# A change to a kernel

A Trainium2 kernel in Tile for eight cores. Each change is traced through the code before it is run; then its result is given, and at the end why.

## The inputs

From the reference program:

~~~python
D_MODEL = 1024
BATCH = 1
SEQ = 1024
DEPTH = 1
GRID_W = 64
CTX_LEN = 256
D_MIX = D_MODEL
D_CONV = D_MIX // 2
CONV_HEADS = 8
CONV_HEAD_DIM = D_CONV // CONV_HEADS
D_CONV_H = (CONV_HEADS // 2) * CONV_HEAD_DIM
D_SSM = D_MIX - D_CONV
SSM_GROUP = 16
SSM_GROUPS = D_SSM // SSM_GROUP
SSM_STATE = 64
D_IN = 3 * D_CONV + D_SSM
D_FF = 2816
N_MOD = 9
EPS = 1e-6
DT_MIN = 1e-3
DT_MAX = 1e-1
kernel_name = "hymba_style_conv_s5_macaron_dit_block"
_drawn_inputs = setup_float32
def setup_float32(seed: int = 0) -> dict:
    key = jax.random.key(0)
    ks = iter(jax.random.split(key, 40))
    f32 = jnp.float32
    def nrm(shape, scale):
        return scale * jax.random.normal(next(ks), shape, f32)
    def gain(shape):
        return 1.0 + nrm(shape, 0.05)
    L = DEPTH
    G, P, H = SSM_GROUPS, SSM_STATE, SSM_GROUP
    return {
        'x': nrm((BATCH, SEQ, D_MODEL), 1.0),
        'c': nrm((BATCH, D_MODEL), 1.0),
        'ctx': nrm((BATCH, CTX_LEN, D_MODEL), 1.0),
        'c_ctx': nrm((D_MODEL,), 1.0),
        'w_ada': nrm((L, D_MODEL, N_MOD * D_MODEL), 0.5 * D_MODEL ** -0.5),
        'b_ada': nrm((L, N_MOD * D_MODEL), 0.02),
        'ffn1_g_pre': gain((L, D_MODEL)),
        'ffn1_g_post': gain((L, D_MODEL)),
        'ffn1_w_gu': nrm((L, D_MODEL, 2 * D_FF), D_MODEL ** -0.5),
        'ffn1_w_down': nrm((L, D_FF, D_MODEL), D_FF ** -0.5),
        'mix_g_pre': gain((L, D_MODEL)),
        'mix_g_post': gain((L, D_MODEL)),
        'w_in': nrm((L, D_MODEL, D_IN), D_MODEL ** -0.5),
        'conv_w': nrm((L, 3, D_CONV), 3 ** -0.5),
        'ssm_lam_re': -0.5 + nrm((L, 2, G, P), 0.01),
        'ssm_lam_im': math.pi * jnp.arange(P, dtype=f32) + nrm((L, 2, G, P), 0.01),
        'ssm_log_dt': jax.random.uniform(next(ks), (L, 2, G), f32, math.log(DT_MIN), math.log(DT_MAX)),
        'ssm_b_re': nrm((L, 2, G, P, H), H ** -0.5),
        'ssm_b_im': nrm((L, 2, G, P, H), H ** -0.5),
        'ssm_c_re': nrm((L, 2, G, H, P), 0.5),
        'ssm_c_im': nrm((L, 2, G, H, P), 0.5),
        'ssm_d': nrm((L, D_SSM), 0.5),
        'w_glu': nrm((L, D_SSM, D_SSM), D_SSM ** -0.5),
        'b_glu': nrm((L, D_SSM), 0.02),
        'w_out': nrm((L, D_MIX, D_MODEL), D_MIX ** -0.5),
        'ffn2_g_pre': gain((L, D_MODEL)),
        'ffn2_g_post': gain((L, D_MODEL)),
        'ffn2_w_gu': nrm((L, D_MODEL, 2 * D_FF), D_MODEL ** -0.5),
        'ffn2_w_down': nrm((L, D_FF, D_MODEL), D_FF ** -0.5),
    }
def setup_float32(seed=0):
    import zlib
    import numpy as np
    out = dict(_drawn_inputs(seed))
    spreads = {}
    factors = {'ctx': 173.64,
     'c_ctx': 41.032,
     'ffn1_g_pre': 4.784,
     'ffn1_g_post': 6.721,
     'mix_g_post': 3.53,
     'ssm_lam_re': 200.0,
     'b_glu': 55.137,
     'ffn2_g_pre': 5.712,
     'ffn2_g_post': 7.574,
     'w_glu': 2.683,
     'ssm_lam_im': 3.648,
     'ssm_log_dt': 4.189,
     'ssm_b_re': 4.015,
     'ssm_b_im': 3.853,
     'ssm_c_re': 4.018,
     'ssm_c_im': 4.025}
    for name, (base, spread) in spreads.items():
        noise = np.random.default_rng([zlib.crc32(name.encode()), seed]).standard_normal(out[name].shape)
        drawn = base * np.exp(spread * noise) if base else spread * noise
        out[name] = jnp.asarray(drawn.astype(out[name].dtype))
    for name, factor in factors.items():
        out[name] = (out[name] * factor).astype(out[name].dtype)
    return out
def setup_inputs():
    return {k: jnp.asarray(v).astype(jnp.bfloat16) for k, v in setup_float32(0).items()}
~~~

## The kernel

This version passes the check below. Parts that the changes do not touch are left out, as marked.

~~~python
import math
import concourse.bass as bass
from concourse import mybir
from concourse.replica_groups import get_hbm_peer
BF = mybir.dt.bfloat16
F32 = mybir.dt.float32
I32 = mybir.dt.int32
AF = mybir.ActivationFunctionType
ALU = mybir.AluOpType
POOL = mybir.EngineType.Pool
P = 128
GROUPS = [list(range(8))]
EPS = 1e-6
# ... lines 14 to 16 left out
NX, NC = 128, 32
NT = NX + NC
# ... lines 19 to 36 left out
class Kernel:
    def __init__(self, tc, ins, outs, pool, psum):
        self.tc, self.nc, self.ins, self.out = tc, tc.nc, ins, outs[0]
        self.pool, self.psum = pool, psum
        self.flip = 0
    def sb(self, shape, dtype, name, tag=None, bufs=1):
        if tag is None:
            return self.pool.tile(shape, dtype, name=name)
        return self.pool.tile(shape, dtype, name=name, tag=tag, bufs=bufs)
    def ps(self, shape, dtype, tag):
        return self.psum.tile(shape, dtype, name="ps_" + tag, tag=tag)
    def exchange(self, out, src, kind, pattern):
        with self.tc.collective(replica_groups=GROUPS, shared_outs=[out], sems=1) as cc:
            inc = cc.remote_dma_broadcast_einops(out, src, remote_sem=cc.sems[0], **{kind: pattern})
            cc.wait_inc(cc.sems[0], inc, acquire=[out])
    def to_peer(self, pairs, stream):
        tc = self.tc
        with tc.collective(replica_groups=GROUPS, shared_outs=[o for o, _ in pairs], sems=len(pairs), stream=stream) as cc:
            for arm in tc.SwitchCoreId([POOL], n=128):
                peer = get_hbm_peer(arm.pa)
                for (o, src), sem in zip(pairs, cc.sems):
                    cc.remote_dma(o, src, remote_sem=sem, pid=peer.peer_pid, routing_id=peer.peer_routing_id, dma_engine_mask=peer.peer_dma_mask)
            for (o, _), sem in zip(pairs, cc.sems):
                cc.wait_inc(sem, 16, acquire=[o])
    def rsqrt(self, v, shape, name, out=None):
        nc = self.nc
        y = self.sb(shape, F32, name + "_y")[:]
        t = self.sb(shape, F32, name + "_t")[:]
        nc.vector.tensor_scalar(out=y.bitcast(I32), in0=v.bitcast(I32), scalar1=1, scalar2=None, op0=ALU.arith_shift_right)
        nc.vector.tensor_scalar(out=y.bitcast(I32), in0=y.bitcast(I32), scalar1=-1.0, scalar2=float(0x5F3759DF), op0=ALU.mult, op1=ALU.add)
        for _ in range(2):
            nc.vector.scalar_tensor_tensor(out=t, in0=y, scalar=-0.5, in1=y, op0=ALU.mult, op1=ALU.mult)
            nc.vector.tensor_tensor(out=t, in0=t, in1=v, op=ALU.mult)
            nc.vector.scalar_tensor_tensor(out=y, in0=t, scalar=1.5, in1=y, op0=ALU.add, op1=ALU.mult)
        return y
    def evac(self, out, in_):
        self.flip ^= 1
        if self.flip:
            self.nc.scalar.copy(out=out, in_=in_)
        else:
            self.nc.vector.tensor_copy(out=out, in_=in_)
    def rms_scale(self, out, sums):
        t = self.sb([P, NT], F32, "rms", "rms", 2)[:, 0 : out.shape[-1]]
        self.nc.scalar.activation(out=t, in_=sums, func=AF.Sqrt, scale=1.0 / 1024.0, bias=self.eps[:])
        with self.nc.allow_low_precision(reason="the scale multiplies bf16 activations"):
            self.nc.vector.reciprocal(out=out, in_=t)
# ... lines 83 to 96 stand in the diff
    def load_down(self, name, after=None):
        src = self.ins[name][0].rearrange("(f p) c -> p f c", p=P)
        tiles = []
        for i, (a, b) in enumerate(((0, 6), (6, 11))):
            w = self.sb([P, b - a, 1024], BF, name + str(i), "wd%d" % i)
            if i == 0:
                self.hold(w[0:1, 0, 0:1], after)
# ... lines 104 to 115 stand in the diff
            pg = self.ps([P, m], F32, "g")
            for k in range(8):
                nc.tensor.matmul(pg[:], lhsT=w[:, k, 0, cs], rhs=rhs(k, j), start=k == 0, stop=k == 7)
            pu = self.ps([P, m], F32, "u")
            for k in range(8):
                nc.tensor.matmul(pu[:], lhsT=w[:, k, 1, cs], rhs=rhs(k, j), start=k == 0, stop=k == 7)
# ... lines 122 to 127 stand in the diff
        py = self.ps([P, 2, cols.stop - cols.start], F32, "y")
        for i in range(2):
            d = 2 * j + i
            for f in range(11):
                w = wd[0][:, f] if f < 6 else wd[1][:, f - 6]
                self.nc.tensor.matmul(py[:, i, :], lhsT=w[:, d * 128 : (d + 1) * 128], rhs=act[:, f, cols], start=f == 0, stop=f == 10)
        return py
    def down(self, act, cols, wd, half):
        py = self.ps([P, 512], F32, "y")
        for f in range(11):
            w = wd[0][:, f] if f < 6 else wd[1][:, f - 6]
            self.nc.tensor.matmul(py[:], lhsT=act[:, f, cols], rhs=w[:, half * 512 : half * 512 + 512], start=f == 0, stop=f == 10)
        return py
    def add_normed(self, y, gp, x, name, next_norm):
        nc, sb = self.nc, self.sb
        V = nc.vector
        ss = sb([P, 4], F32, name + "_ss")
# ... lines 145 to 148 left out
        for i in range(2):
            sqj = sb([P, 512], BF, name + "_sq", "A", 4)
            nc.scalar.activation(out=sqj[:], in_=ys[1 - i], func=AF.Square, accum_out=ss[:, 1 - i : 2 - i])
            V.tensor_tensor(out=z[:, i], in0=ys[i], in1=gp[:, 512 * i : 512 * i + 512], op=ALU.mult)
        V.tensor_tensor(out=ss[:, 0:1], in0=ss[:, 0:1], in1=ss[:, 1:2], op=ALU.add)
        self.rms_scale(r[:, 0:1], ss[:, 0:1])
        for i in range(2):
            V.scalar_tensor_tensor(out=o[:, i], in0=z[:, i], scalar=r[:, 0:1], in1=x[:, 512 * i : 512 * i + 512], op0=ALU.mult, op1=ALU.add)
            if next_norm:
                sqj = sb([P, 512], BF, name + "_sq", "A", 4)
                nc.scalar.activation(out=sqj[:], in_=o[:, i], func=AF.Square, accum_out=ss[:, 2 + i : 3 + i])
        if not next_norm:
            return o
        V.tensor_tensor(out=ss[:, 2:3], in0=ss[:, 2:3], in1=ss[:, 3:4], op=ALU.add)
        self.rms_scale(r[:, 1:2], ss[:, 2:3])
        return o, r[:, 1:2]
    def spread(self, col, name, tag):
        bc = self.sb([P, 8, P], BF, name, tag)
        self.nc.gpsimd.tensor_copy(out=bc[:], in_=col.unsqueeze(2).to_broadcast([P, 8, P]))
        return bc
    def row_of(self, bc, ident, name):
        nc = self.nc
        o = self.sb([P, 1024], BF, name)
        for half in range(2):
            ps = self.ps([P, 4, P], F32, "u")
            for k in range(4):
                nc.tensor.matmul(ps[:, k, :], lhsT=bc[:, 4 * half + k, :], rhs=ident, start=True, stop=True)
# ... lines 176 to 182 stand in the diff
        tc, nc, ins, sb = self.tc, self.nc, self.ins, self.sb
        V = nc.vector
        pid = nc.sync.partition_id()
        hf = pid & 1
        gpid = nc.gpsimd.partition_id()
# ... lines 188 to 194 stand in the diff
        self.eps = sb([P, 1], F32, "eps")
        V.memset(self.eps[:], EPS)
        warm = sb([P, 1], F32, "warm")
        nc.scalar.activation(out=warm[:], in_=self.ones[:, 0:1], func=AF.Silu)
        vec = sb([P, P], BF, "vec")
        dtr = sb([4, 2], BF, "dtr")
        wada = sb([P, 9216], BF, "wada", "wada")[:].rearrange("p (g k c) -> p g k c", k=8, g=3)
        wa = ins["w_ada"][0].rearrange("(k p) c -> p k c", p=P)
# ... lines 203 to 208 stand in the diff
        nc.sync.dma_start(out=xp[:], in_=ins["x"][0, bass.ds(hf * -128 + 128, 128), :])
        nc.sync.dma_start(out=cc[0:32, :], in_=ins["ctx"][0, bass.ds(hf * 32, 32), :])
        nc.sync.dma_start(out=cc[32:64, :], in_=ins["ctx"][0, bass.ds(hf * -32 + 32, 32), :])
        nc.sync.dma_start(out=wada[:, 0], in_=wa[:, :, bass.ds(pid * 384, 384)])
# ... lines 213 to 221 stand in the diff
        V.memset(hor[:, 0:256], 1.0)
        V.memset(hor[:, 256:512], 0.0)
# ... lines 224 to 230 stand in the diff
            for i, r in enumerate(("re", "im")):
# ... lines 232 to 247 stand in the diff
                for k in range(8):
                    nc.tensor.matmul(pa[:, i, :], lhsT=wada[:, g, k, i * 128 : (i + 1) * 128], rhs=cs[:, k, :], start=k == 0, stop=k == 7)
            ma = sb([P, 6], F32, "ma%d" % g)
            V.tensor_copy(out=ma[:], in_=pa[:].rearrange("p i w -> p (i w)"))
            mr = sb([P, 8, 6], F32, "mr%d" % g)
            self.exchange(mr[:], ma[:], "repeat", "R p f -> S p R f")
            return mr
        def finish_ada(g, mr):
            md[g] = sb([P, 24, 2], F32, "md%d" % g)
            V.tensor_tensor(out=md[g][:], in0=mr[:].rearrange("p r (i w) -> p (r i) w", w=2), in1=vT[:, g * 24 : g * 24 + 24].unsqueeze(2).to_broadcast([P, 24, 2]), op=ALU.add)
        def pre_mods(g, w):
            gs = sb([P, 8], F32, "gs%d%d" % (g, w))
            V.scalar_tensor_tensor(out=gs[:], in0=md[g][:, 8:16, w], scalar=1.0, in1=gcols[2 * g], op0=ALU.add, op1=ALU.mult)
            sh = sb([P, 8], F32, "sh%d%d" % (g, w))
            V.tensor_copy(out=sh[:], in_=md[g][:, 0:8, w])
            return gs, sh
        def post_mods(g, w, scale):
# ... lines 265 to 327 stand in the diff
        gs1c, sh1c = pre_mods(1, 1)
        gp1x = post_mods(1, 0, 1.0)
        gs2x, sh2x = pre_mods(2, 0)
        gp2x = post_mods(2, 0, 0.5)
        GP, GS, SH = (sb([P, 8, NT], BF, n) for n in ("GP", "GS", "SH"))
        for t, vx, vc in ((GP, gp0x, gp0c), (GS, gs1x, gs1c), (SH, sh1x, sh1c)):
            nc.gpsimd.tensor_copy(out=t[:, :, NC:NT], in_=vx[:].unsqueeze(2).to_broadcast([P, 8, NX]))
            nc.gpsimd.tensor_copy(out=t[:, :, 0:NC], in_=vc[:].unsqueeze(2).to_broadcast([P, 8, NC]))
        bcs = self.spread(gp1x[:], "gp1bc", "row_bc"), self.spread(gp2x[:], "gp2bc", "xo")
        wi = ins["w_in"][0].rearrange("(k p) c -> p k c", p=P)
        win = [None] * 4
        wglu = None
        def load_win(sec, slot, after=None):
            w = sb([P, 6144 if slot else 4096], BF, "win%d" % sec, "gu%d" % slot)
            self.hold(w[0:1, 0:1], after)
# ... lines 343 to 347 left out
        rc1 = sb([P, 8, NT], BF, "rc1", "rc")
        self.to_peer([(rc1[:], snd1[:])], "f1")
        w = load_win(0, 3, rc1[0:1, 0, 0:1])
        wglu = w[:, 4096:6144].rearrange("p (k c) -> p k c", k=4)
        nc.sync.dma_start(out=wglu, in_=ins["w_glu"][0].rearrange("(k p) c -> p k c", p=P))
        wout = sb([P, 8, 1024], BF, "wout", "wada")
        self.hold(wout[0:1, 0, 0:1], rc1[0:1, 0, 0:1])
        nc.sync.dma_start(out=wout[:], in_=ins["w_out"][0].rearrange("(k p) c -> p k c", p=P))
        with tc.manual_schedule(engines={mybir.EngineType.PE, mybir.EngineType.DVE, mybir.EngineType.Activation}):
            y1 = sb([P, 8, NT], BF, "y1", "y")
            z = sb([P, 8, NT], BF, "z", "r_z")
            x1 = xT
            h = sb([P, 8, NT], BF, "h")
            sq = sb([P, 8, NT], BF, "sq", "n_pr")
            tot = self.ps([P, NT], F32, "m")
            def add_sums(tot, ks):
                for i in ks:
                    nc.tensor.matmul(tot[:], lhsT=self.ones[:], rhs=sq[:, i, :], start=i == 0, stop=i == 7)
            for j in range(4):
                k = slice(2 * j, 2 * j + 2)
                py = self.down_t(act, slice(0, NT), wd1, j)
                V.tensor_tensor(out=y1[:, k, :], in0=rc1[:, k, :], in1=py[:], op=ALU.add)
                nc.scalar.activation(out=sq[:, k, :], in_=y1[:, k, :], func=AF.Square)
# ... lines 371 to 435 left out
            for b in range(2):
                sl = slice(64 * b, 64 * b + 64)
# ... lines 438 to 446 left out
            for half in range(2):
                pt = self.ps([P, 4, P], BF, "m")
# ... lines 449 to 470 left out
            for th in range(2):
                pt = self.ps([64, 4, 128], F32, "u")
# ... lines 473 to 483 left out
            for b in range(2):
                sl = slice(64 * b, 64 * b + 64)
# ... lines 486 to 496 left out
            for m in range(4):
                pz = self.ps([P, P], F32, ("g", "u")[m % 2])
                for k in range(4):
                    nc.tensor.matmul(pz[:], lhsT=wglu[:, k, m * 128 : (m + 1) * 128], rhs=mixr[:, 4 + k, :], start=k == 0, stop=k == 3)
                nc.scalar.activation(out=sg[:, m, :], in_=pz[:], func=AF.Tanh, bias=bgl[:, m : m + 1])
                V.scalar_tensor_tensor(out=mixv[:, 4 + m], in0=sg[:, m], scalar=1.0, in1=mixr[:, 4 + m], op0=ALU.add, op1=ALU.mult)
            self.preload(AF.Sqrt, sg[0:1, 3, 0:1])
            for k in range(4, 8):
                w_out(k)
            self.keep_warm(wout[:, 0, 0:512], 20)
            x2, rx2 = self.add_normed(lambda i: po[i][:], gp1row, x1t, "m2", True)
            self.preload(AF.Silu, rx2[0:1])
            H2 = sb([P, 2, 8, NX], BF, "H2", "XT")
            x2f = x2[:].rearrange("p i d -> p (i d)")
            diag = sb([P, P], BF, "diag")
            V.tensor_scalar(out=diag[:], in0=ident[:], scalar1=rx2, scalar2=None, op0=ALU.mult)
            pts = []
            for half in range(2):
                pt = self.ps([P, 4, P], F32, "m")
                for k in range(4):
                    kk = 4 * half + k
                    nc.tensor.matmul(pt[:, k, :], lhsT=x2f[:, kk * 128 : (kk + 1) * 128], rhs=diag[:], start=True, stop=True)
                pts.append(pt)
            for k in range(4):
                nc.scalar.activation(out=H2[:, 0, k + 4, :], in_=pts[1][:, k, :], func=AF.Identity, scale=gs2x[:, k + 4 : k + 5], bias=sh2x[:, k + 4 : k + 5])
                V.tensor_scalar(out=H2[:, 0, k, :], in0=pts[0][:, k, :], scalar1=gs2x[:, k : k + 1], scalar2=sh2x[:, k : k + 1], op0=ALU.mult, op1=ALU.add)
        self.to_peer([(H2[:, 1], H2[:, 0])], "gather")
        wgu2.append(self.load_gu("ffn2_w_gu", hf, 3, H2[0:1, 1, 0, 0:1]))
        wd2 = self.load_down("ffn2_w_down", H2[0:1, 1, 0, 0:1])
        with tc.manual_schedule(engines={mybir.EngineType.PE}):
            act = self.gate_up(lambda k, j: H2[:, :, k, :] if j is None else H2[:, j, k, :], NX, wgu2)
        snd2 = sb([P, 1024], BF, "snd2", "own")
        for half in range(2):
            py = self.down(act, slice(NX, 2 * NX), wd2, half)
            self.evac(snd2[:, 512 * half : 512 * half + 512], py[:])
# ... lines 532 to 534 left out
        def y_half(i):
            py = self.down(act, slice(0, NX), wd2, i)
            V.tensor_tensor(out=y2[:, i], in0=rc2[:, 512 * i : 512 * i + 512], in1=py[:], op=ALU.add)
            return y2[:, i]
        x3 = self.add_normed(y_half, gp2row, x2[:].rearrange("p i d -> p (i d)"), "m3", False)
        for i in range(2):
# ... lines 541 to 546 stand in the diff
        def tt(o, a, b, op):
            V.tensor_tensor(out=o, in0=a, in1=b, op=op)
        def ts(o, a, s1, s2, o0, o1):
            V.tensor_scalar(out=o, in0=a, scalar1=s1, scalar2=s2, op0=o0, op1=o1) if s2 is not None else V.tensor_scalar(out=o, in0=a, scalar1=s1, scalar2=None, op0=o0)
        self.selB = sb([64, 4, 240], BF, "selB")
        nc.gpsimd.memset(self.selB[:], 0.0)
        nc.gpsimd.tensor_copy(out=self.selB[:, :, 112:128], in_=ident[0:64, 0:64].rearrange("p (g h) -> p g h", g=4))
        self.selT = sb([P, 8, 112], BF, "selT")
        nc.gpsimd.memset(self.selT[:], 0.0)
        nc.gpsimd.tensor_scalar(out=self.selT[:, :, 48:64], in0=ident[:].rearrange("p (t h) -> p t h", t=8), scalar1=0.5, scalar2=None, op0=ALU.mult)
        dg = self.dg = sb([64, 5, 64], BF, "dg")
        cw = sb([64, 5], F32, "cw")
        mh = s2T[0:64, 23:24]
        V.tensor_copy(out=cw[:, 0:1], in_=s2T[0:64, 21:22])
        V.tensor_scalar(out=cw[:, 1:3], in0=s2T[0:64, 20:23:2], scalar1=mh, scalar2=None, op0=ALU.mult)
# ... lines 562 to 574 stand in the diff
            if add:
                ts(dst, src, add, None, ALU.add, None)
            elif dst is not src:
                V.tensor_copy(out=dst, in_=src)
            ts(t[:], dst, MAGIC, None, ALU.add, None)
            ts(t[:], t[:], MAGIC, None, ALU.subtract, None)
            tt(dst, dst, t[:], ALU.subtract)
        self.nfr = 0
        ph = s4("ph")
# ... lines 584 to 606 stand in the diff
        V.tensor_copy(out=p8[:], in_=fs[:, :, 10])
        s160 = lambda n: sb([P, 4, 160], F32, "t_" + n, *(("A", 4) if n in ("np", "f1", "f2") else ()))
        np_, f1, f2 = s160("np"), s160("f1"), s160("f2")
        tt(np_[:], p8[:].unsqueeze(2).to_broadcast([P, 4, 160]), nv[:].unsqueeze(1).to_broadcast([P, 4, 160]), ALU.mult)
        self.sinT, self.cosT, self.nsinT = (sb([P, 4, 160], BF, "t_" + n) for n in ("sin", "cos", "nsin"))
# ... lines 612 to 617 stand in the diff
        nc.scalar.activation(out=sn[:], in_=fs[:], func=AF.Sin, scale=SIN_SCALE)
        nc.scalar.activation(out=cs[:], in_=fc[:], func=AF.Sin, scale=SIN_SCALE)
        nc.scalar.activation(out=sh2[:], in_=phs[:], func=AF.Sin, scale=SIN_SCALE / 2.0)
        nc.scalar.activation(out=self.sinT[:], in_=f1[:], func=AF.Sin, scale=SIN_SCALE)
        nc.scalar.activation(out=self.cosT[:], in_=f2[:], func=AF.Sin, scale=SIN_SCALE)
        nc.scalar.activation(out=self.nsinT[:], in_=f1[:], func=AF.Sin, scale=-SIN_SCALE)
        self.rho = sb([P, 4, 160], F32, "rho")
        nc.gpsimd.tensor_copy(out=self.rho[:], in_=mag[:, :, 10:11].to_broadcast([P, 4, 160]))
        nc.gpsimd.memset(self.rho[:, :, 0:1], 0.0)
# ... lines 627 to 632 stand in the diff
        V.scalar_tensor_tensor(out=t1[:], in0=sh2[:], scalar=-2.0, in1=sh2[:], op0=ALU.mult, op1=ALU.mult)
        tt(re1[:], t0[:], t1[:], ALU.add)
        V.tensor_copy(out=im1[:], in_=Li[:, :, 9])
        den = s4("den")
        tt(t0[:], lr, lr, ALU.mult)
        tt(t1[:], li, li, ALU.mult)
        tt(den[:], t0[:], t1[:], ALU.add)
        V.reciprocal(out=den[:], in_=den[:])
        cr, ci = s4("cr"), s4("ci")
        tt(t0[:], re1[:], lr, ALU.mult)
        tt(t1[:], im1[:], li, ALU.mult)
        tt(cr[:], t0[:], t1[:], ALU.add)
        tt(cr[:], cr[:], den[:], ALU.mult)
        tt(t0[:], im1[:], lr, ALU.mult)
        tt(t1[:], re1[:], li, ALU.mult)
        tt(ci[:], t0[:], t1[:], ALU.subtract)
        tt(ci[:], ci[:], den[:], ALU.mult)
        b16 = lambda x: x.unsqueeze(2).to_broadcast([P, 4, 16])
        s16 = lambda n: sb([P, 4, 16], F32, "b_" + n)
        Br, Bi, u0, u1 = s16("Br"), s16("Bi"), s16("u0"), s16("u1")
        tt(u0[:], braw[0][:], b16(cr[:]), ALU.mult)
        tt(u1[:], braw[1][:], b16(ci[:]), ALU.mult)
        tt(Br[:], u0[:], u1[:], ALU.subtract)
        tt(u0[:], braw[1][:], b16(cr[:]), ALU.mult)
        tt(u1[:], braw[0][:], b16(ci[:]), ALU.mult)
        tt(Bi[:], u0[:], u1[:], ALU.add)
        C = []
        for i in range(2):
            pt = self.ps([P, 64], BF, "m")
            nc.tensor.transpose(pt[:], craw[i][:].rearrange("q d p -> q (d p)"), ident[0:64, 0:64])
            c = sb([P, 4, 16], F32, "C%d" % i)
            V.tensor_copy(out=c[:].rearrange("p g h -> p (g h)"), in_=pt[:])
            C.append(c)
        def products(lre, lim, x, y, nm):
            bl = lambda t: t.unsqueeze(3).to_broadcast([P, 4, 9, 16])
            bx = lambda t: t[:].unsqueeze(2).to_broadcast([P, 4, 9, 16])
            q = [sb([P, 4, 9, 16], F32, "cm_%s%d" % (nm, i), "A", 4) for i in range(4)]
# ... lines 670 to 681 stand in the diff
                for g in range(4):
# ... lines 683 to 688 stand in the diff
            nc.gpsimd.memset(w[:], 0.0)
        fl = lambda t: t.rearrange("p g n h -> p g (n h)")
        for r, o in ((F, 8), (B, 0)):
# ... lines 692 to 701 stand in the diff
        for gg in range(2):
            g = 2 * half + gg
            for s in range(8):
                for i, (z, w) in enumerate(((Zr, self.W[0]), (Zi, self.W[1]))):
                    self.nc.tensor.matmul(pm[:, gg, :], lhsT=z[:, g, 112 - 16 * s : 240 - 16 * s], rhs=w[:, g, 8 - s : 16 - s, :].rearrange("p t h -> p (t h)"), start=s == 0 and i == 0, stop=s == 7 and i == 1)
        return pm
    def chunk_matrix(self, pm, ident, s2T, half):
        if half == 0:
            self.M = self.sb([P, 4, P], BF, "Mx")
        for gg in range(2):
            g = 2 * half + gg
            self.nc.vector.scalar_tensor_tensor(out=self.M[:, g, :], in0=ident[:], scalar=s2T[:, 24 + g : 25 + g], in1=pm[:, gg, :], op0=ALU.mult, op1=ALU.add)
    def state_inputs(self, Uf, j):
        nc, sb = self.nc, self.sb
        v = []
        for i, tag in enumerate(("g", "u")):
            p = self.ps([P, 2, 160], F32, tag)
            for gg in range(2):
                g = 2 * j + gg
                nc.tensor.matmul(p[0:64, gg, :], lhsT=self.BL[i][:, g, 0:64], rhs=Uf[:, g, :], start=True, stop=True)
                for c in (slice(0, 32), slice(32, 160)):
                    nc.tensor.matmul(p[64:128, gg, c], lhsT=self.BL[i][:, g, 64:128], rhs=Uf[:, g, c][:, ::-1], start=True, stop=True)
            o = sb([P, 2, 160], BF, "v%d%d" % (i, j))
            nc.scalar.copy(out=o[:], in_=p[:])
            v.append(o)
        return v
    def rotate(self, v, j, i, E):
        gs = slice(2 * j, 2 * j + 2)
        ta, tb = (self.sb([P, 2, 160], BF, "rot%d%d%s" % (i, j, n), "rot", 8) for n in "ab")
        E.tensor_tensor(out=ta[:], in0=v[i][:], in1=self.cosT[:, gs], op=ALU.mult)
        E.tensor_tensor(out=tb[:], in0=v[1 - i][:], in1=(self.nsinT if i else self.sinT)[:, gs], op=ALU.mult)
        E.tensor_tensor(out=ta[:], in0=ta[:], in1=tb[:], op=ALU.add)
        return ta
    def scan(self, t, j, i):
        g = self.sb([P, 2, 160], BF, "gs%d%d" % (i, j))
        fl = lambda x: x.rearrange("p g n -> p (g n)")
        self.nc.vector.tensor_tensor_scan(out=fl(g[:]), data0=fl(self.rho[:, 2 * j : 2 * j + 2]), data1=fl(t[:]), initial=0.0, op0=ALU.mult, op1=ALU.add)
        return g
    def unrotate(self, gs, j, E):
        p = self.sb([P, 4, 2, 128], BF, "prd%d" % j, ("n_pr", "r_z")[j])
        gr, gi = (g[:, :, 31:159] for g in gs)
        co, si, ns = (t[:, 2 * j : 2 * j + 2, 31:159] for t in (self.cosT, self.sinT, self.nsinT))
        for i, (a, b) in enumerate(((gr, co), (gi, ns), (gr, si), (gi, co))):
            E.tensor_tensor(out=p[:, i], in0=a, in1=b, op=ALU.mult)
        return p
    def readout(self, Uf, st, yg, j):
        nc = self.nc
        py = self.ps([P, 2, 128], F32, "y")
# ... lines 750 to 758 left out
    with tc.tile_pool(name="sb", bufs=1) as pool, tc.tile_pool(name="ps", bufs=2, space=bass.MemoryType.PSUM) as psum:
        with tc.manual_schedule(engines={mybir.EngineType.SP}):
            Kernel(tc, ins, outs, pool, psum).build()
~~~

## The check

Each version is built for the chip and then run in the instruction-level simulator with its race detector on. The run must end, and the outputs must be finite and agree with the reference within bounds. A version can fail by a data race, a semaphore race, a deadlock, NaN or inf, wrong values, a read of memory that it has not written, or a refusal by the build. The simulator fills memory that was never written with NaN and refuses most reads of bytes that still belong to an earlier tile. Tile gives a tile its slot at its first write; tiles of one tag take their slots in the order in which the code first writes them, while other ready work may be reordered; a deadlock over slots is found when the kernel is built. The race detector takes semaphore waits and drains, with what follows from them, as order. Queue order serves between TensorE's matmuls and transposes, except in the row-tile case below; on another engine it does not order a compute instruction's write after an earlier compute instruction's read, whatever the distance. It also counts as data races, when nothing orders them, two engines on one PSUM bank and 32-partition quadrant, reads included; two matmuls from different row tiles of one tiling mode into one bank and quadrant; and two Pool instructions in which different Q7 cores both read or both write the same 16 partitions, the cores being counted from each operand's start partition. A wait on an engine's compute instruction covers its earlier compute instructions. Most reads of SBUF or PSUM bytes last written under another tensor's name are refused, padding included.

## Change 1, to the kernel above

~~~diff
--- before.py
+++ after.py
@@ -83,14 +83,14 @@
     def preload(self, func, after):
         t = self.sb([1, 1], F32, "preload", "preload", 2)
         self.nc.scalar.activation(out=t[:], in_=after, func=func, scale=0.0, bias=self.eps[0:1, :])
-    def hold(self, tile_elem, after):
+    def hold(self, tile_elem, after, engine=None):
         if after is not None:
-            self.nc.gpsimd.tensor_copy(out=tile_elem, in_=after)
-    def load_gu(self, name, h, i, after=None):
+            (engine or self.nc.gpsimd).tensor_copy(out=tile_elem, in_=after)
+    def load_gu(self, name, h, i, after=None, engine=None):
         src = self.ins[name][0].rearrange("(k p) c -> p k c", p=P)
         a, b = FG[i]
         w = self.sb([P, 8, 2, 128 * (b - a)], BF, name + str(i), "gu%d" % i)
-        self.hold(w[0:1, 0, 0, 0:1], after)
+        self.hold(w[0:1, 0, 0, 0:1], after, engine)
         for j in range(2):
             self.nc.sync.dma_start(out=w[:, :, j, :], in_=src[:, :, bass.ds(h * 1408 + (j * 2816 + a * 128), 128 * (b - a))])
         return w
@@ -104,12 +104,12 @@
             self.nc.sync.dma_start(out=w[:], in_=src[:, a:b, :])
             tiles.append(w)
         return tiles
-    def gate_up(self, rhs, n, wgu):
+    def gate_up(self, rhs, n, wgu, then=None):
         nc = self.nc
         act = self.sb([P, 11, 2 * NT], BF, "ffn_act", "ffn_act")
         work = [(i, f, j) for j in (0, 1) for i in (0,) for f in range(*FG[0])]
         work += [(i, f, None) for i in (1, 2, 3) for f in range(*FG[i])]
-        for i, f, j in work:
+        for step, (i, f, j) in enumerate(work):
             w, a = wgu[i], FG[i][0]
             cs = slice((f - a) * 128, (f - a) * 128 + 128)
             m, o = (2 * n, 0) if j is None else (n, j * n)
@@ -122,6 +122,8 @@
             sg = self.sb([P, 2 * NT], BF, "ffn_sg", "ffn_sg", 2)
             nc.scalar.activation(out=sg[:, 0:m], in_=pg[:], func=AF.Silu)
             nc.vector.tensor_tensor(out=act[:, f, o : o + m], in0=sg[:, 0:m], in1=pu[:], op=ALU.mult)
+            for fn in (then or {}).get(step, ()):
+                fn()
         self.preload(AF.Sqrt, act[0:1, 10, 0:1])
         return act
     def down_t(self, act, cols, wd, j):
@@ -176,7 +178,7 @@
             nc.scalar.copy(out=o[:, 512 * half : 512 * half + 512], in_=ps[:].rearrange("p k d -> p (k d)"))
         return o
     def keep_warm(self, rhs, n):
-        p = self.ps([P, 512], F32, "g")
+        p = self.ps([P, rhs.shape[-1]], F32, "g")
         for i in range(n):
             self.nc.tensor.matmul(p[:], lhsT=self.ones[:], rhs=rhs, start=True, stop=True)
     def build(self):
@@ -188,7 +190,7 @@
         ident = sb([P, P], BF, "ident")
         nc.gpsimd.memset(ident[:], 0.0)
         nc.gpsimd.affine_select(out=ident[:], in_=ident[:], pattern=[[-1, P]], base=0, channel_multiplier=1, compare_op=ALU.not_equal, fill=1.0)
-        st2 = sb([64, P], BF, "st2")
+        st2 = sb([32, P], BF, "st2")
         V.memset(st2[:], 0.0)
         self.ones = sb([P, P], BF, "ones")
         V.memset(self.ones[:], 1.0)
@@ -203,6 +205,9 @@
         a, q = nc.scalar, nc.gpsimd
         a.dma_start(out=st2[0:8, :], in_=ins["c"][0, :].rearrange("(k p) -> k p", p=P))
         a.dma_start(out=st2[8:16, :], in_=ins["c_ctx"][:].rearrange("(k p) -> k p", p=P))
+        a.dma_start(out=dtr[:], in_=ins["ssm_log_dt"][0].rearrange("d g -> g d"))
+        a.dma_start(out=vec[120:124, :], in_=ins["ssm_lam_re"][0].rearrange("d g p -> g d p"))
+        a.dma_start(out=vec[124:128, :], in_=ins["ssm_lam_im"][0].rearrange("d g p -> g d p"))
         xo, xp = sb([P, 1024], BF, "xo", "xo"), sb([P, 1024], BF, "xp", "own")
         cc = sb([64, 1024], BF, "cc", "y")
         nc.sync.dma_start(out=xo[:], in_=ins["x"][0, bass.ds(hf * 128, 128), :])
@@ -213,9 +218,7 @@
         q.dma_start(out=vec[0:72, :], in_=ins["b_ada"][0, :].rearrange("(k p) -> k p", p=P))
         gains = ["ffn1_g_pre", "ffn1_g_post", "mix_g_pre", "mix_g_post", "ffn2_g_pre", "ffn2_g_post"]
         for i, nm in enumerate(gains):
-            (nc.sync if i < 2 else q).dma_start(out=vec[72 + 8 * i : 80 + 8 * i, :], in_=ins[nm][0, :].rearrange("(k p) -> k p", p=P))
-        q.dma_start(out=vec[120:124, :], in_=ins["ssm_lam_re"][0].rearrange("d g p -> g d p"))
-        q.dma_start(out=vec[124:128, :], in_=ins["ssm_lam_im"][0].rearrange("d g p -> g d p"))
+            (nc.sync if i < 4 else q).dma_start(out=vec[72 + 8 * i : 80 + 8 * i, :], in_=ins[nm][0, :].rearrange("(k p) -> k p", p=P))
         wgu1 = [self.load_gu("ffn1_w_gu", hf, 0)]
         nc.sync.dma_start(out=st2[16:20, :], in_=ins["b_glu"][0, :].rearrange("(k p) -> k p", p=P))
         hor = sb([1, 512], BF, "hor", "A", 4)
@@ -224,7 +227,6 @@
         nc.sync.dma_start(out=st2[20:23, 0:64], in_=ins["conv_w"][0, :, bass.ds(pid * 64, 64)])
         nc.sync.dma_start(out=st2[23:24, 0:64], in_=hor[:, bass.ds(pid * 64, 64)])
         nc.sync.dma_start(out=st2[24:28, :], in_=ins["ssm_d"][0, :].rearrange("(g h) -> g h", h=16).unsqueeze(1).to_broadcast([4, 8, 16]))
-        nc.sync.dma_start(out=dtr[:], in_=ins["ssm_log_dt"][0].rearrange("d g -> g d"))
         braw = [sb([P, 4, 16], BF, "braw%d" % i) for i in range(2)]
         craw = [sb([64, 2, 64], BF, "craw%d" % i) for i in range(2)]
         def load_rest(md0):
@@ -232,16 +234,11 @@
                 for d in range(2):
                     nc.sync.dma_start(out=braw[i][64 * d : 64 * d + 64, :, :], in_=ins["ssm_b_" + r][0, d].rearrange("g p h -> p g h"))
                 nc.sync.dma_start(out=craw[i][:], in_=ins["ssm_c_" + r][0].rearrange("d g h p -> (g h) d p"))
-            wgu1.append(self.load_gu("ffn1_w_gu", hf, 1, md0))
+            wgu1.append(self.load_gu("ffn1_w_gu", hf, 1, md0, V))
+            wgu1.extend(self.load_gu("ffn1_w_gu", hf, i) for i in (2, 3))
             for g in (1, 2):
                 nc.sync.dma_start(out=wada[:, g], in_=wa[:, :, bass.ds(pid * 384 + g * 3072, 384)])
-            wgu1.extend(self.load_gu("ffn1_w_gu", hf, i) for i in (2, 3))
             return self.load_down("ffn1_w_down")
-        pt = self.ps([P, 64], BF, "m")
-        nc.tensor.transpose(pt[:, 0:16], st2[0:16, :], ident[0:16, 0:16])
-        cs = sb([P, 8, 2], BF, "cs")
-        nc.scalar.activation(out=cs[:], in_=pt[:, 0:16].rearrange("p (w k) -> p k w", w=2), func=AF.Silu)
-        md = [None] * 3
         def ada(g):
             pa = self.ps([P, 3, 2], F32, "m")
             for i in range(3):
@@ -265,63 +262,89 @@
             gp = sb([P, 8], F32, "gp%d%d" % (g, w))
             V.scalar_tensor_tensor(out=gp[:], in0=md[g][:, 16:24, w], scalar=scale, in1=gcols[2 * g + 1], op0=ALU.mult, op1=ALU.mult)
             return gp
-        vT = sb([P, P], F32, "vT")
-        gcols = [vT[:, 72 + 8 * i : 80 + 8 * i] for i in range(6)]
-        mr0 = ada(0)
-        ss = sb([P, 3], F32, "ss")
-        V.memset(ss[:], 1.0)
-        rows = [(xo, 128), (xp, 128), (cc, 64)]
-        for i, (t, n) in enumerate(rows):
-            sqj = sb([P, 1024], BF, "sqj", "A", 4)
-            nc.scalar.activation(out=sqj[0:n, :], in_=t[0:n, :], func=AF.Square, accum_out=ss[0:n, i : i + 1])
-        V.tensor_scalar(out=ss[:], in0=ss[:], scalar1=1.0 / 1024.0, scalar2=EPS, op0=ALU.mult, op1=ALU.add)
-        rr = self.rsqrt(ss[:], [P, 3], "rr")
-        XT = sb([P, 8, 2, NT], BF, "XT", "XT")
-        def transpose8(src, n, sink):
-            for half in range(2):
-                pt = self.ps([P, 4, P], BF, "m")
-                for k in range(4):
-                    kk = half * 4 + k
-                    nc.tensor.transpose(pt[:, k, 0:n], src[0:n, kk * 128 : (kk + 1) * 128], ident[0:n, 0:n])
-                sink(slice(half * 4, half * 4 + 4), pt)
-        for i, (t, n) in enumerate(rows):
-            xn = sb([P, 1024], BF, "xn", "A", 4)
-            V.tensor_scalar(out=xn[0:n, :], in0=t[0:n, :], scalar1=rr[0:n, i : i + 1], scalar2=None, op0=ALU.mult)
-            if i < 2:
-                transpose8(xn, n, lambda k, p, i=i: self.evac(XT[:, k, i, NC:NT], p[:]))
-            else:
-                transpose8(xn, n, lambda k, p: self.evac(XT[:, k, :, 0:NC], p[:, :, 0:64].rearrange("p k (j t) -> p k j t", j=2)))
-        pv = self.ps([P, P], BF, "m")
-        nc.tensor.transpose(pv[:], vec[:], ident[:])
-        V.tensor_copy(out=vT[:], in_=pv[:])
-        finish_ada(0, mr0)
-        gs0x, sh0x = pre_mods(0, 0)
-        gs0c, sh0c = pre_mods(0, 1)
-        for k in range(8):
-            for sl, gs, sh in ((slice(NC, NT), gs0x, sh0x), (slice(0, NC), gs0c, sh0c)):
-                if k in (3, 6):
-                    nc.scalar.activation(out=XT[:, k, :, sl], in_=XT[:, k, :, sl], func=AF.Identity, scale=gs[:, k : k + 1], bias=sh[:, k : k + 1])
+        with tc.manual_schedule(engines={mybir.EngineType.PE}):
+            self.keep_warm(self.ones[:], 32)
+            pt = self.ps([P, 16], BF, "g")
+            nc.tensor.transpose(pt[:], st2[0:16, :], ident[0:16, 0:16])
+            cs = sb([P, 8, 2], BF, "cs")
+            md = [None] * 3
+            st3 = sb([4, P], BF, "st3")
+            V.tensor_copy(out=st3[:].rearrange("g (d p) -> g d p", d=2), in_=dtr[:].unsqueeze(2).to_broadcast([4, 2, 64]))
+            pdt = self.ps([P, 4], BF, "u")
+            nc.tensor.transpose(pdt[:], st3[:], ident[0:4, 0:4])
+            ss = sb([P, 3], F32, "ss")
+            V.memset(ss[:], 1.0)
+            rows = [(xo, 128), (xp, 128), (cc, 64)]
+            for i, (t, n) in enumerate(rows):
+                sqj = sb([P, 1024], BF, "sqj", "A", 4)
+                if i == 1:
+                    V.scalar_tensor_tensor(out=sqj[0:n, :], in0=t[0:n, :], scalar=1.0, in1=t[0:n, :], op0=ALU.mult, op1=ALU.mult, accum_out=ss[0:n, i : i + 1])
                 else:
-                    V.tensor_scalar(out=XT[:, k, :, sl], in0=XT[:, k, :, sl], scalar1=gs[:, k : k + 1], scalar2=sh[:, k : k + 1], op0=ALU.mult, op1=ALU.add)
-        gp0x, gp0c = post_mods(0, 0, 0.5), post_mods(0, 1, 0.5)
-        wd1 = load_rest(md[0][0:1, 0, 0:1])
-        V.tensor_copy(out=st2[32:33, 0:1], in_=XT[0:1, 7, 0, 0:1])
-        V.tensor_copy(out=st2[32:36, :].rearrange("g (d p) -> g d p", d=2), in_=dtr[:].unsqueeze(2).to_broadcast([4, 2, 64]))
-        pt = self.ps([P, 64], BF, "m")
-        nc.tensor.transpose(pt[:, 0:36], st2[0:36, :], ident[0:36, 0:36])
-        s2T = sb([P, 36], F32, "s2T")
-        V.tensor_copy(out=s2T[:], in_=pt[:, 0:36])
-        mr1, mr2 = ada(1), ada(2)
-        xT = sb([P, 8, NT], BF, "xT")
-        transpose8(xo, 128, lambda k, p: self.evac(xT[:, k, NC:NT], p[:]))
-        transpose8(cc, 32, lambda k, p: self.evac(xT[:, k, 0:NC], p[:, :, 0:32]))
-        self.ssm_params(ident, vT, s2T, braw, craw)
-        selB, selT = self.selB, self.selT
-        act = self.gate_up(lambda k, j: XT[:, k].rearrange("p j t -> p (j t)") if j is None else XT[:, k, j], NT, wgu1)
-        snd1 = sb([P, 8, NT], BF, "snd1", "own")
-        for j in range(4):
-            py = self.down_t(act, slice(NT, 2 * NT), wd1, j)
-            self.evac(snd1[:, 2 * j : 2 * j + 2, :], py[:])
+                    nc.scalar.activation(out=sqj[0:n, :], in_=t[0:n, :], func=AF.Square, accum_out=ss[0:n, i : i + 1])
+                if i == 0:
+                    nc.scalar.activation(out=cs[:], in_=pt[:].rearrange("p (w k) -> p k w", w=2), func=AF.Silu)
+            vT = sb([P, P], F32, "vT")
+            gcols = [vT[:, 72 + 8 * i : 80 + 8 * i] for i in range(6)]
+            pv = self.ps([P, P], BF, "y")
+            nc.tensor.transpose(pv[:], vec[:], ident[:])
+            V.tensor_copy(out=vT[:], in_=pv[:])
+            V.tensor_scalar(out=ss[:], in0=ss[:], scalar1=1.0 / 1024.0, scalar2=EPS, op0=ALU.mult, op1=ALU.add)
+            rr = self.rsqrt(ss[:], [P, 3], "rr")
+            mr0 = ada(0)
+            self.ssm_decay(vT, pdt)
+            XT = sb([P, 8, 2, NT], BF, "XT", "XT")
+            def transpose8(src, n, sink):
+                for half in range(2):
+                    pt = self.ps([P, 4, P], BF, "m")
+                    for k in range(4):
+                        kk = half * 4 + k
+                        nc.tensor.transpose(pt[:, k, 0:n], src[0:n, kk * 128 : (kk + 1) * 128], ident[0:n, 0:n])
+                    sink(slice(half * 4, half * 4 + 4), pt)
+            for i, (t, n) in enumerate(rows):
+                xn = sb([P, 1024], BF, "xn", "A", 4)
+                V.tensor_scalar(out=xn[0:n, :], in0=t[0:n, :], scalar1=rr[0:n, i : i + 1], scalar2=None, op0=ALU.mult)
+                if i < 2:
+                    transpose8(xn, n, lambda k, p, i=i: self.evac(XT[:, k, i, NC:NT], p[:]))
+                else:
+                    transpose8(xn, n, lambda k, p: self.evac(XT[:, k, :, 0:NC], p[:, :, 0:64].rearrange("p k (j t) -> p k j t", j=2)))
+            self.keep_warm(self.ones[:], 8)
+            wd1 = load_rest(mr0[0:1, 0, 0:1])
+            finish_ada(0, mr0)
+            gs0x, sh0x = pre_mods(0, 0)
+            gs0c, sh0c = pre_mods(0, 1)
+            for k in range(8):
+                for sl, gs, sh in ((slice(NC, NT), gs0x, sh0x), (slice(0, NC), gs0c, sh0c)):
+                    if k in (3, 6):
+                        nc.scalar.activation(out=XT[:, k, :, sl], in_=XT[:, k, :, sl], func=AF.Identity, scale=gs[:, k : k + 1], bias=sh[:, k : k + 1])
+                    else:
+                        V.tensor_scalar(out=XT[:, k, :, sl], in0=XT[:, k, :, sl], scalar1=gs[:, k : k + 1], scalar2=sh[:, k : k + 1], op0=ALU.mult, op1=ALU.add)
+            s2T = sb([P, 28], F32, "s2T")
+            xT = sb([P, 8, NT], BF, "xT")
+            gp0, late = [], []
+            def small_vectors():
+                pt = self.ps([P, 28], BF, "m")
+                nc.tensor.transpose(pt[:], st2[0:28, :], ident[0:28, 0:28])
+                V.tensor_copy(out=s2T[:], in_=pt[:])
+            params = self.ssm_params(ident, vT, s2T, braw, craw)
+            part = lambda: next(params, None)
+            then = {
+                1: [lambda: gp0.extend(post_mods(0, w, 0.5) for w in (0, 1)), small_vectors, part],
+                2: [lambda: transpose8(xo, 128, lambda k, p: self.evac(xT[:, k, NC:NT], p[:]))],
+                3: [lambda: transpose8(cc, 32, lambda k, p: self.evac(xT[:, k, 0:NC], p[:, :, 0:32])), part],
+                4: [part],
+                5: [part],
+                6: [part],
+                8: [part],
+                9: [part, lambda: late.append(ada(1))],
+                10: [part, lambda: late.append(ada(2))],
+            }
+            act = self.gate_up(lambda k, j: XT[:, k].rearrange("p j t -> p (j t)") if j is None else XT[:, k, j], NT, wgu1, then)
+            (gp0x, gp0c), (mr1, mr2) = gp0, late
+            selB, selT = self.selB, self.selT
+            snd1 = sb([P, 8, NT], BF, "snd1", "own")
+            for j in range(4):
+                py = self.down_t(act, slice(NT, 2 * NT), wd1, j)
+                self.evac(snd1[:, 2 * j : 2 * j + 2, :], py[:])
         finish_ada(1, mr1)
         finish_ada(2, mr2)
         gs1x, sh1x = pre_mods(1, 0)
@@ -541,6 +564,22 @@
             oall = sb([P, 8, 512], BF, "oall%d" % i, ("wada", "gu1")[i])
             self.exchange(oall[:], x3[:, i], "repeat", "R p f -> S p R f")
             nc.sync.dma_start(out=self.out[0, :, 512 * i : 512 * i + 512].rearrange("(r t) d -> t r d", t=128), in_=oall[:])
+    def ssm_decay(self, vT, pdt):
+        nc, sb = self.nc, self.sb
+        G = nc.gpsimd
+        dt, self.a, self.b = (sb([P, 4], F32, "p_" + n) for n in ("dt", "a", "b"))
+        kv = self.kv = sb([P, 11], F32, "kv")
+        G.iota(kv[0:64, 0:9], pattern=[[1, 9]], base=0, channel_multiplier=0, allow_small_or_imprecise_dtypes=True)
+        G.iota(kv[64:128, 0:9], pattern=[[-1, 9]], base=8, channel_multiplier=0, allow_small_or_imprecise_dtypes=True)
+        G.memset(kv[:, 9:10], 1.0)
+        G.memset(kv[:, 10:11], 8.0)
+        nc.scalar.activation(out=dt[:], in_=pdt[:], func=AF.Exp)
+        G.tensor_tensor(out=self.a[:], in0=vT[:, 120:124], in1=dt[:], op=ALU.mult)
+        ka, self.mag = (sb([P, 4, 11], F32, "q_" + n) for n in ("ka", "mag"))
+        G.tensor_tensor(out=ka[:], in0=self.a[:].unsqueeze(2).to_broadcast([P, 4, 11]), in1=kv[:].unsqueeze(1).to_broadcast([P, 4, 11]), op=ALU.mult)
+        nc.scalar.activation(out=self.mag[:], in_=ka[:], func=AF.Exp)
+        self.preload(AF.Silu, self.mag[0:1, 0, 0:1])
+        G.tensor_tensor(out=self.b[:], in0=vT[:, 124:128], in1=dt[:], op=ALU.mult)
     def ssm_params(self, ident, vT, s2T, braw, craw):
         nc, sb = self.nc, self.sb
         V = nc.vector
@@ -562,13 +601,9 @@
         V.tensor_tensor(out=cw[:, 3:5], in0=s2T[0:64, 20:23:2], in1=cw[:, 1:3], op=ALU.subtract)
         for i in range(5):
             V.tensor_scalar(out=dg[:, i, :], in0=ident[0:64, 0:64], scalar1=cw[:, i : i + 1], scalar2=None, op0=ALU.mult)
-        lr, li, ldt = vT[:, 120:124], vT[:, 124:128], s2T[:, 32:36]
+        lr, li = vT[:, 120:124], vT[:, 124:128]
         s4 = lambda n: sb([P, 4], F32, "p_" + n)
-        dt = s4("dt")
-        nc.scalar.activation(out=dt[:], in_=ldt, func=AF.Exp)
-        a, b = s4("a"), s4("b")
-        tt(a[:], lr, dt[:], ALU.mult)
-        tt(b[:], li, dt[:], ALU.mult)
+        a, b, mag = self.a, self.b, self.mag
         def frac(dst, src, add, scratch=None):
             t = scratch if scratch is not None else sb(list(dst.shape), F32, "fr%d" % self.nfr, "fr%d" % dst.shape[-1], 1)
             self.nfr += 1
@@ -584,23 +619,16 @@
         ts(ph[:], b[:], 1.0 / TWO_PI, None, ALU.mult, None)
         phs = s4("phs")
         frac(phs[:], ph[:], 0)
-        kv = sb([P, 11], F32, "kv")
-        nc.gpsimd.iota(kv[0:64, 0:9], pattern=[[1, 9]], base=0, channel_multiplier=0, allow_small_or_imprecise_dtypes=True)
-        nc.gpsimd.iota(kv[64:128, 0:9], pattern=[[-1, 9]], base=8, channel_multiplier=0, allow_small_or_imprecise_dtypes=True)
-        nc.gpsimd.memset(kv[:, 9:10], 1.0)
-        nc.gpsimd.memset(kv[:, 10:11], 8.0)
         b49 = lambda x: x.unsqueeze(2).to_broadcast([P, 4, 11])
-        k49 = kv[:].unsqueeze(1).to_broadcast([P, 4, 11])
+        k49 = self.kv[:].unsqueeze(1).to_broadcast([P, 4, 11])
         s9 = lambda n: sb([P, 4, 11], F32, "q_" + n)
-        ka, kp = s9("ka"), s9("kp")
-        tt(ka[:], b49(a[:]), k49, ALU.mult)
+        kp = s9("kp")
         tt(kp[:], b49(phs[:]), k49, ALU.mult)
-        mag = s9("mag")
-        nc.scalar.activation(out=mag[:], in_=ka[:], func=AF.Exp)
         fs, fc = s9("fs"), s9("fc")
         frac(fs[:], kp[:], 0)
         frac(fc[:], kp[:], 0.25)
         sn, cs = s9("sn"), s9("cs")
+        yield
         nv = sb([P, 160], F32, "nv")
         nc.gpsimd.iota(nv[:], pattern=[[1, 160]], base=0, channel_multiplier=0, allow_small_or_imprecise_dtypes=True)
         p8 = s4("p8")
@@ -612,6 +640,7 @@
         f0 = sb([P, 4, 160], F32, "t_f0", "A", 4)
         frac(f1[:], np_[:], 0, f0)
         frac(f2[:], np_[:], 0.25, f0)
+        yield
         tanh_a = s4("tha")
         sh2 = s4("sh2")
         nc.scalar.activation(out=tanh_a[:], in_=a[:], func=AF.Tanh, scale=0.5)
@@ -627,6 +656,7 @@
         Lr, Li = s9("Lr"), s9("Li")
         tt(Lr[:], mag[:], cs[:], ALU.mult)
         tt(Li[:], mag[:], sn[:], ALU.mult)
+        yield
         re1, im1, t0, t1 = s4("re1"), s4("im1"), s4("t0"), s4("t1")
         V.scalar_tensor_tensor(out=t0[:], in0=mag[:, :, 9], scalar=1.0, in1=tanh_a[:], op0=ALU.add, op1=ALU.mult)
         tt(t0[:], t0[:], cs[:, :, 9], ALU.mult)
@@ -670,12 +700,21 @@
             for o, l, v in ((q[0], lre, x), (q[1], lim, y), (q[2], lim, x), (q[3], lre, y)):
                 V.tensor_tensor(out=o[:], in0=bl(l), in1=bx(v), op=ALU.mult)
             return q
+        yield
         F, B = slice(0, 64), slice(64, 128)
         q = products(Lr[:, :, 0:9][:, :, ::-1], Li[:, :, 0:9][:, :, ::-1], Br, Bi, "b")
-        self.BL = []
+        bls = []
         for i in range(2):
             bl = sb([P, 4, 9, 16], BF, "BQ%d" % i)
             V.tensor_tensor(out=bl[:], in0=q[2 * i][:], in1=q[2 * i + 1][:], op=ALU.add if i else ALU.subtract)
+            bls.append(bl)
+        self.Z = sb([P, 4, 240], BF, "Zr"), sb([P, 4, 240], BF, "Zi")
+        for z, src in zip(self.Z, (Br, Bi)):
+            nc.gpsimd.memset(z[:], 0.0)
+            nc.gpsimd.tensor_copy(out=z[:, :, 112:128], in_=src[:])
+        yield
+        self.BL = []
+        for i, bl in enumerate(bls):
             pt = self.ps([P, 2, 4, P], BF, "m")
             o = sb([P, 4, P], BF, "BLT%d" % i)
             for d in range(2):
@@ -683,6 +722,7 @@
                     nc.tensor.transpose(pt[:, d, g, :], bl[:, g, 1 - d : 9 - d].rearrange("p s h -> p (s h)"), ident[:])
                 nc.scalar.copy(out=o[:, :, 64 * d : 64 * d + 64], in_=pt[:, d, :, 64 * d : 64 * d + 64])
             self.BL.append(o)
+        yield
         q = products(Lr[:, :, 0:9], Li[:, :, 0:9], C[0], C[1], "c")
         W = [sb([P, 4, 17, 16], BF, "W%d" % i) for i in range(2)]
         for w in W:
@@ -692,10 +732,7 @@
             V.tensor_tensor(out=W[0][r, :, o : o + 9], in0=q[0][r], in1=q[1][r], op=ALU.subtract)
             V.scalar_tensor_tensor(out=fl(W[1][r, :, o : o + 9]), in0=fl(q[2][r]), scalar=-1.0, in1=fl(q[3][r]), op0=ALU.mult, op1=ALU.subtract)
         self.W = W
-        self.Z = sb([P, 4, 240], BF, "Zr"), sb([P, 4, 240], BF, "Zi")
-        for z, src in zip(self.Z, (Br, Bi)):
-            nc.gpsimd.memset(z[:], 0.0)
-            nc.gpsimd.tensor_copy(out=z[:, :, 112:128], in_=src[:])
+        yield
     def within_chunk(self, half):
         Zr, Zi = self.Z
         pm = self.ps([P, 2, P], F32, "g")
~~~

### Trace

1. Hunks in order.
 - `hold`/`load_gu`: optional `engine`.
 - `gate_up`: a `then` dict of callbacks by step.
 - `keep_warm`: PSUM width taken from `rhs`, tag "g".
 - `st2`: 64 to 32 partitions.
 - `dtr`, `vec[120:124]`, `vec[124:128]` loads move to the ACT queue. Gains 2 and 3 move to SP.
 - `load_rest`: hold on V, and `wgu1` 2 and 3 before `wada` 1 and 2.
 - Main body: put under PE manual order. New `st3`, `pdt` (tag "u"), `pt` (tag "g"), `pv` (tag "y"), one square on V with `accum_out`, `s2T` 36 to 28 columns, `ada(1)`/`ada(2)` and `ssm_params` spread over `gate_up`.
 - New `ssm_decay`, on Pool and ACT.
 - `ssm_params` becomes a generator, with the `Z` build moved earlier.

2. Callback counts. `load_win` gives slot 0 4096 elements and the others 6144. A `load_gu` tile is 2048*(b-a), so the groups fit widths 2,3,3,3 = 11 = the f range of `down_t`. `FG` itself is left out. `work` then has 2*2 + 9 = 13 steps, 0 to 12, and the largest key is 10, so every callback fires. `part` stands at 1,3,4,5,6,8,9,10: eight calls. Yields: after `sn, cs`; after `frac(f2...)`; after `Li`; after `products`; after `Z`; after `BL`; after `self.W = W`: seven. Calls 1 to 7 (steps 1 to 9) reach the seven yields, and the eighth ends the generator through `next(params, None)`. All of `ssm_params` is emitted, and `selB, selT` are read after `gate_up`.

3. Are names ready at each part? Step 1 runs `post_mods`, `small_vectors`, then part 1, which reads `s2T[0:64, 20:23]`, `21`, `23`: written by `V.tensor_copy(out=s2T[:], ...)` just before. `md[0]` comes from `finish_ada(0, mr0)` before `gate_up`. Part 4 transposes `craw`, loaded in `load_rest` ahead of the held load. Part 5 uses `C`, `Br`, `Lr`: parts 3 and 4. Part 6 uses `bls` from part 5, and part 7 uses `C` and `products`. `late` gets `mr1` at step 9 and `mr2` at 10, so the two-element unpack works, and `gp0` has two entries. Closed.

4. `st2` and `s2T`. Rows 0:8, 8:16, 16:20, 20:23, 23:24, 24:28 are the last users, and `ldt` (32:36) is gone. `V.memset(st2[:], 0.0)` covers the unloaded right halves of 20:24. The transpose takes rows 0:28 into `[P, 28]`. `chunk_matrix` reads `24 + g`, at most 27. In bounds.

5. dt path. `st3[:].rearrange("g (d p) -> g d p", d=2)` is written whole from `dtr`, 4x2 broadcast to 4x2x64. The transpose gives partition d*64+p, column g, the same values as the former rows 32:36. `pdt` has 4 bf16 columns, an even contiguous run, which the Trainium skill's PSUM page needs for a 2-byte transpose to land element by element; 16 and 28 columns are even too. ACT reads bf16 PSUM, and Pool never touches `pdt`: its inputs are `vT`, `dt`, `a`, `kv`, all SBUF. `vT` is written before `ssm_decay` is emitted.

6. The Pool chain. The iota on `kv[64:128]` starts at partition 64, and `ka` reads `kv[:]` from partition 0. Could other Q7 cores read stale bytes? The GPSIMD page of the Trainium skill says that consecutive Pool instructions are no barrier and a semaphore wait is needed. Here it is a read-after-write on the tile `kv`, which Tile tracks per access and for which it generates the semaphores; nothing stands in a `tile_critical`. The iota and `memset(kv[:, 9:10])` both write partitions 64:128 with cores counted differently, in disjoint bytes. The four instructions are moved verbatim, with the same order and operands, so this write pair is not new, though the neighbouring Pool work can differ. Some doubt stays; no new conflicting pair is seen.

7. PSUM slots: four tags by two = eight banks. "g": `keep_warm` slot 0, `pt` slot 1, second `keep_warm` slot 0 (TensorE after TensorE), step 0 `pg` slot 1 after `cs` has read `pt`. "u": `pdt` slot 0, step 0 `pu` slot 1, step 1 `pu` slot 0 after the Exp. "y": `pv`, copied out, then `down_t`. "m": `pa`, then the transpose tiles, each evacuated by V or ACT. `BLT`'s `pt` is 2*4*128*2 = 2048 bytes, one bank. Each tile is read only where it was written.

8. Tag "A", four slots: hor, sqj0, sqj1, sqj2; then xn0 takes a free slot of the tag, hor's only once the `st2[23:24]` DMA has read it. That DMA sits on SP before the hold in `load_rest`, so it cannot be stuck behind it. xn1 and xn2 follow the squares. Later np, f1, f0, f2 by first write, then four `cm_b` after the Sin reads in part 3, then four `cm_c` after the `BQ` ops in part 5. Each wait points at earlier code.

9. SP order against PE order. SP: x, ctx, `wada[:,0]`, gains, `wgu1[0]`, st2 rows, braw, craw, `wgu1[1]` (held on `mr0`), `wgu1[2]`, `wgu1[3]`, `wada` 1 and 2, wd1. PE: warm, `pt`, `pdt`, `pv`, ada(0), transposes, gate_up. Does `mr0` depend on anything behind the hold? ada(0) needs `wada[:,0]`, `cs` (from `st2[0:16]`, loaded on ACT) and, by PE order, `pv`, whose vec rows come from ACT, the Pool queue and early SP. All precede the hold. Step 4 needs `wgu1[1]`; step 9 needs `wada[:,1]`, behind the gu loads only, whose slots have no earlier tenant. No cycle.

10. PE waiting on the parts. At step 8 the BL transposes wait for V's `BQ`, which needs V, ACT and Pool work of parts 1 to 5. That rests on `Br`, `C`, `mag`, and the step 5 craw transposes earlier on PE. `pg`/`pu` reuse needs Silu and multiply of two steps earlier. Dependencies all run backward in code order, and V and ACT are scheduled from them. No deadlock.

11. Collectives. ada(0), ada(1), ada(2), "f1" keep their order on every core. `mr0` is read by V in the hold: `cc.wait_inc(..., acquire=[out])` precedes it, as it precedes `finish_ada`'s read. ada(1) and ada(2) now sit under a PE manual region; the printed lines show no conflict with that.

12. New operands. `scalar_tensor_tensor` with `accum_out=ss[0:n, i:i+1]`: both inputs start at partition 0, output bf16, accumulator fp32 in SBUF. Multiplying by 1.0, then by itself, sums squares like the ACT form. The accumulator output is known to the VectorE page of the Trainium skill; whether the builder exposes it on this call is not settled by the printed lines. Hold on V copies fp32 to bf16 at partition 0, and the weight DMA then overwrites it. `preload` receives `[1,1]`.

13. Values. `a`, `b`, `ka`, `mag` have the same formulas on Pool in fp32. `Z` moves ahead of `W` and reads finished `Br`, `Bi`. `xT` is still taken from raw `xo` and `cc`, whose slots ("xo", "y") are reused only later. SBUF growth is `st3`, 256 bytes, less 32 for `s2T`; the total cannot be formed.

14. Weighing. Nothing certain fails. The riskiest new access is Pool's read of `kv`, written by an iota that starts at partition 64; the tracked dependence through `in1=kv[:].unsqueeze(1)` closes it. What remains is the V accumulator form and the Pool write pair. Expected: the version passes.

Verdict before the run: it passes the check (chance of passing: 82 in 100).

### Result

The version passed the check.

## Why change 1 passed

A near version read memory that it had not written, or went out of bounds:

~~~text
concourse.bass_interp.WorkerFailure: Worker process crashed during simulation: 1 (exit code 1), 2 (exit code 1), 3 (exit code 1), 4 (exit code 1), 6 (exit code 1), 7 (exit code 1), 8 (exit code 1)
Worker 1 raised RuntimeError: Attempt to read data for sbuf tensor ss_198 (id: 25) accessed memory that's partially uninitialized
(The other workers' errors are in this exception's `raised`, and on stderr.)
~~~

From that version to this one:

~~~diff
--- before.py
+++ after.py
@@ -274,4 +274,5 @@
             nc.tensor.transpose(pdt[:], st3[:], ident[0:4, 0:4])
             ss = sb([P, 3], F32, "ss")
+            V.memset(ss[:], 1.0)
             rows = [(xo, 128), (xp, 128), (cc, 64)]
             for i, (t, n) in enumerate(rows):
~~~

The place where it could most easily have broken is `ss`. Its tile is `[P, 3]`, but the squares fill only `ss[0:n, i : i + 1]`, and `rows = [(xo, 128), (xp, 128), (cc, 64)]` gives n = 64 for the third column. Partitions 64 to 127 of column 2 therefore get no square. The next reader takes everything: `V.tensor_scalar(out=ss[:], in0=ss[:], scalar1=1.0 / 1024.0, ...)`, and `self.rsqrt(ss[:], [P, 3], "rr")` follows.

What keeps this right is `V.memset(ss[:], 1.0)`, which writes all 128 x 3 elements before the accumulator outputs overwrite their parts. The old block had the same line; the change moved the block and carried it along.

The near version differs by that one line, and its message names the tile: "Attempt to read data for sbuf tensor ss_198 ... partially uninitialized". "Partially" fits the 64 unwritten elements of column 2. The reading instruction is not named; in the printed code that `tensor_scalar` is the first instruction to read `ss`. The deciding rule, that memory never written may as a rule not be read, comes from the check and the message.

The other new risks close as well: `pdt` is read by ACT only, the eight `part` calls exhaust seven yields, and the held `wgu1` load waits only on work issued before it.

The trace in hindsight. The forecast was right, but the trace never tested the access on which the near version failed: step 12 looks at `ss[0:n, i:i+1]` for legality and does not ask who writes column 2 in partitions 64 to 127.

Step 9's "`wada[:,1]`, behind the gu loads only, whose slots have no earlier tenant" does not repeat that `wgu1[1]` is also held, by the V copy of `mr0`, though its own SP list says so. Its conclusion stands, since `mr0` depends on nothing behind that load.

Step 3 is false in "Part 5 uses `C`": part 5 calls `products` with `Br` and `Bi`, and `C` is first used in part 7. Step 10 repeats the slip where it rests `BQ` on `C` and the `craw` transposes. Both only add a dependence on earlier code, so their conclusions stand.

Step 13 puts `mag` on Pool; it is an Exp on ACT, `nc.scalar.activation(out=self.mag[:], in_=ka[:], func=AF.Exp)`, as it was before the change.

Step 2 rests on the left-out `FG`. Its widths 2, 3, 3, 3 agree with the printed slot sizes.

The pass settles, for the build and the simulator, step 12's doubt about `accum_out` on V and step 6's about the Pool writes of `kv`. Chip behaviour: not run.

To carry over. When a block that fills a tile by row ranges of different lengths is moved or rewritten, check that a full write still precedes the first whole-tile read, here the `memset` of `ss` before `tensor_scalar` on `ss[:]`.
